# Closing layer norm redivided among engines, with two of the four output stores moved to the ScalarE queue

A Trainium2 kernel in raw Bass, reviewed for correctness before it was run.

## The reference

~~~python
import math
import jax, jax.numpy as jnp
from jax import lax
import numpy as np
D_MODEL = 1024
BATCH = 1
SEQ = 256
DEPTH = 1
N_Q_HEADS = 8
N_KV_HEADS = 4
GQA_GROUP = N_Q_HEADS // N_KV_HEADS
HEAD_DIM = 128
WINDOW = 128
BLOCK = 128
N_HALO = -(-WINDOW // BLOCK)
NEG_INF = -1e30
CONV_CH = D_MODEL
CONV_WIDTH = 31
CONV_PAD = (CONV_WIDTH - 1) // 2
CONV_IN_W = 2 * CONV_CH
Q_W = N_Q_HEADS * HEAD_DIM
KV_W = N_KV_HEADS * HEAD_DIM
GATE_W = 2 * D_MODEL
Q_OFF = CONV_IN_W
K_OFF = Q_OFF + Q_W
V_OFF = K_OFF + KV_W
G_OFF = V_OFF + KV_W
IN_WIDTH = G_OFF + GATE_W
N_GROUPS = 4
EXPERTS_PER_GROUP = 8
N_EXPERTS = N_GROUPS * EXPERTS_PER_GROUP
TOP_K = 2
EXPERT_HIDDEN = D_MODEL // 4
LN_EPS = 1e-5
DEEPNORM_ALPHA = (2.0 * DEPTH) ** 0.25
DEEPNORM_BETA = (8.0 * DEPTH) ** -0.25
kernel_name = "hybrid_conv_swa_hmoe_encoder"
def layer_norm(x, g, b):
    xf = x.astype(jnp.float32)
    mu = xf.mean(-1, keepdims=True)
    var = jnp.square(xf - mu).mean(-1, keepdims=True)
    return ((xf - mu) * lax.rsqrt(var + LN_EPS) * g + b).astype(x.dtype)
def conformer_conv(u, w_dw, b_dw, ln_g, ln_b, w_proj):
    a, gate = jnp.split(u, 2, axis=-1)
    h = a * jax.nn.sigmoid(gate)
    h = lax.conv_general_dilated(
        h, w_dw[:, None, :].astype(h.dtype), window_strides=(1,),
        padding=((CONV_PAD, CONV_PAD),),
        dimension_numbers=("NWC", "WIO", "NWC"),
        feature_group_count=CONV_CH) + b_dw
    h = jax.nn.silu(layer_norm(h, ln_g, ln_b))
    return h @ w_proj
def windowed_gqa(q, k, v, sink, slopes):
    B, S = q.shape[0], q.shape[1]
    nb = S // BLOCK
    span = (2 * N_HALO + 1) * BLOCK
    qb = q.reshape(B, nb, BLOCK, N_KV_HEADS, GQA_GROUP, HEAD_DIM)
    def band(t):
        tp = jnp.pad(t, ((0, 0), (N_HALO * BLOCK, N_HALO * BLOCK), (0, 0), (0, 0)))
        tp = tp.reshape(B, nb + 2 * N_HALO, BLOCK, N_KV_HEADS, HEAD_DIM)
        return jnp.concatenate([tp[:, o:o + nb] for o in range(2 * N_HALO + 1)], axis=2)
    kb, vb = band(k), band(v)
    s = jnp.einsum("bnqhgd,bnshd->bnhgqs", qb, kb,
                   preferred_element_type=jnp.float32) * (HEAD_DIM ** -0.5)
    qi = jnp.arange(BLOCK)[:, None]
    kj = jnp.arange(span)[None, :]
    rel = kj - N_HALO * BLOCK - qi
    kpos = jnp.arange(nb)[:, None, None] * BLOCK - N_HALO * BLOCK + kj
    valid = (jnp.abs(rel) <= WINDOW)[None] & (kpos >= 0) & (kpos < S)
    dist = jnp.abs(rel).astype(jnp.float32)
    alibi = -slopes.reshape(N_KV_HEADS, GQA_GROUP)[:, :, None, None] * dist
    s = jnp.where(valid[None, :, None, None], s + alibi, NEG_INF)
    sk = sink.astype(jnp.float32).reshape(N_KV_HEADS, GQA_GROUP)[:, :, None, None]
    m = jnp.maximum(s.max(-1, keepdims=True), sk)
    p = jnp.exp(s - m)
    p = p / (p.sum(-1, keepdims=True) + jnp.exp(sk - m))
    o = jnp.einsum("bnhgqs,bnshd->bnqhgd", p.astype(v.dtype), vb)
    return o.reshape(B, S, Q_W).astype(q.dtype)
def hierarchical_moe(x, w_rg, b_rg, w_re, b_re, w_gate_up, w_down):
    B, S, D = x.shape
    t = x.reshape(B * S, D)
    g_logits = (t @ w_rg + b_rg).astype(jnp.float32)
    g_prob = jax.nn.softmax(g_logits, axis=-1)
    g_idx = jnp.argmax(g_logits, axis=-1)
    g_w = jnp.take_along_axis(g_prob, g_idx[:, None], axis=-1)
    e_logits = (t @ w_re + b_re).astype(jnp.float32).reshape(-1, N_GROUPS, EXPERTS_PER_GROUP)
    e_in = jnp.take_along_axis(e_logits, g_idx[:, None, None], axis=1)[:, 0]
    e_prob = jax.nn.softmax(e_in, axis=-1)
    top_w, top_i = lax.top_k(e_prob, TOP_K)
    top_w = top_w / top_w.sum(-1, keepdims=True)
    expert_id = g_idx[:, None] * EXPERTS_PER_GROUP + top_i
    weight = g_w * top_w
    comb = (jax.nn.one_hot(expert_id, N_EXPERTS, dtype=jnp.float32) * weight[..., None]).sum(1)
    out = jnp.zeros((B * S, D), jnp.float32)
    for e in range(N_EXPERTS):
        hg, hu = jnp.split(t @ w_gate_up[e], 2, axis=-1)
        out = out + comb[:, e:e + 1] * ((jax.nn.silu(hg) * hu) @ w_down[e])
    return out.astype(x.dtype).reshape(B, S, D)
def setup_inputs(seed: int = 0) -> dict:
    key = jax.random.key(seed)
    ks = jax.random.split(key, 24)
    L, D = DEPTH, D_MODEL
    f32 = jnp.float32
    def nrm(k, shape, scale):
        return jax.random.normal(k, shape, f32) * scale
    x = nrm(ks[0], (BATCH, SEQ, D), 1.0)
    w_in = nrm(ks[1], (L, D, IN_WIDTH), D ** -0.5)
    w_in = w_in.at[:, :, V_OFF:V_OFF + KV_W].multiply(DEEPNORM_BETA)
    return {
        "x": x,
        "w_in": w_in,
        "b_gate": nrm(ks[2], (L, GATE_W), 0.02),
        "w_dw": nrm(ks[3], (L, CONV_WIDTH, CONV_CH), CONV_WIDTH ** -0.5),
        "b_dw": nrm(ks[4], (L, CONV_CH), 0.02),
        "conv_ln_g": 1.0 + nrm(ks[5], (L, CONV_CH), 0.02),
        "conv_ln_b": nrm(ks[6], (L, CONV_CH), 0.02),
        "w_conv_proj": nrm(ks[7], (L, CONV_CH, D), CONV_CH ** -0.5),
        "attn_sink": nrm(ks[8], (L, N_Q_HEADS), 0.5),
        "w_attn_proj": nrm(ks[9], (L, Q_W, D), Q_W ** -0.5),
        "w_out": nrm(ks[10], (L, D, D), D ** -0.5 * DEEPNORM_BETA),
        "ln1_g": 1.0 + nrm(ks[11], (L, D), 0.02),
        "ln1_b": nrm(ks[12], (L, D), 0.02),
        "w_router_group": nrm(ks[13], (L, D, N_GROUPS), D ** -0.5),
        "b_router_group": nrm(ks[14], (L, N_GROUPS), 0.01),
        "w_router_expert": nrm(ks[15], (L, D, N_EXPERTS), D ** -0.5),
        "b_router_expert": nrm(ks[16], (L, N_EXPERTS), 0.01),
        "w_gate_up": nrm(ks[17], (L, N_EXPERTS, D, 2 * EXPERT_HIDDEN), D ** -0.5),
        "w_down": nrm(ks[18], (L, N_EXPERTS, EXPERT_HIDDEN, D), EXPERT_HIDDEN ** -0.5 * DEEPNORM_BETA),
        "ln2_g": 1.0 + nrm(ks[19], (L, D), 0.02),
        "ln2_b": nrm(ks[20], (L, D), 0.02),
    }
def reference(x, w_in, b_gate, w_dw, b_dw, conv_ln_g, conv_ln_b, w_conv_proj, attn_sink,
              w_attn_proj, w_out, ln1_g, ln1_b, w_router_group, b_router_group,
              w_router_expert, b_router_expert, w_gate_up, w_down, ln2_g, ln2_b):
    B, S, _ = x.shape
    slopes = jnp.exp2(-8.0 * jnp.arange(1, N_Q_HEADS + 1, dtype=jnp.float32) / N_Q_HEADS)
    for l in range(DEPTH):
        proj = x @ w_in[l]
        conv_u = proj[..., :Q_OFF]
        q = proj[..., Q_OFF:K_OFF].reshape(B, S, N_Q_HEADS, HEAD_DIM)
        k = proj[..., K_OFF:V_OFF].reshape(B, S, N_KV_HEADS, HEAD_DIM)
        v = proj[..., V_OFF:G_OFF].reshape(B, S, N_KV_HEADS, HEAD_DIM)
        gates = jax.nn.sigmoid(proj[..., G_OFF:] + b_gate[l])
        g_conv, g_attn = gates[..., :D_MODEL], gates[..., D_MODEL:]
        conv_out = conformer_conv(conv_u, w_dw[l], b_dw[l], conv_ln_g[l], conv_ln_b[l], w_conv_proj[l])
        attn_out = windowed_gqa(q, k, v, attn_sink[l], slopes) @ w_attn_proj[l]
        mixed = (g_conv * conv_out + g_attn * attn_out) @ w_out[l]
        x = layer_norm(DEEPNORM_ALPHA * x + mixed, ln1_g[l], ln1_b[l])
        moe = hierarchical_moe(x, w_router_group[l], b_router_group[l], w_router_expert[l],
                               b_router_expert[l], w_gate_up[l], w_down[l])
        x = layer_norm(DEEPNORM_ALPHA * x + moe, ln2_g[l], ln2_b[l])
    return x
_drawn_inputs = setup_inputs
def setup_inputs(seed=0):
    import zlib
    import numpy as np
    out = dict(_drawn_inputs(seed))
    spreads = {}
    factors = {'b_gate': 8.0,
     'b_dw': 7.782,
     'conv_ln_g': 8.0,
     'conv_ln_b': 8.0,
     'attn_sink': 42.046,
     'b_router_group': 5.963,
     'b_router_expert': 17.347,
     'ln2_g': 8.122,
     'ln2_b': 8.38}
    for name, (base, spread) in spreads.items():
        noise = np.random.default_rng([zlib.crc32(name.encode()), seed]).standard_normal(out[name].shape)
        drawn = base * np.exp(spread * noise) if base else spread * noise
        out[name] = __import__('jax').numpy.asarray(drawn.astype(out[name].dtype))
    for name, factor in factors.items():
        out[name] = (out[name] * factor).astype(out[name].dtype)
    return out
~~~

## The kernel before

This version passed the check below.

Parts that the change does not touch are left out, as marked.

~~~python
from contextlib import ExitStack
import concourse.bass as bass
import numpy as np
from concourse import mybir
F32 = mybir.dt.float32
F32R = mybir.dt.float32r
I32 = mybir.dt.int32
ALU = mybir.AluOpType
ACT = mybir.ActivationFunctionType
X_AXIS = mybir.AxisListType.X
P = 128
D = 1024
SEQ = 256
HEADS, KV_HEADS = 8, 4
CONV_WIDTH = 31
PAD = (CONV_WIDTH - 1) // 2
WINDOW = 128
GROUPS, PER_GROUP = 4, 8
EXPERTS = GROUPS * PER_GROUP
HIDDEN = D // 4
LN_EPS = 1e-5
ALPHA = 2.0 ** 0.25
SCALE = float(P) ** -0.5
FAR = 3e32
NEVER = 1e30
NO_LOGIT = -8e30
KT = D // P
TT = SEQ // P
HT = HIDDEN // P
LOGITS = GROUPS + EXPERTS
HALF_ROWS = P // 2
NEEDLES = 8
HALF = 512
ORDER = [c for i in range(KT) for c in (i, KT + i)]
ORDER += list(range(16, 32)) + list(range(40, 48)) + list(range(32, 40))
N_IN = len(ORDER)
B_ATTN, B_CONV, B_OUT = N_IN, N_IN + KT, N_IN + 2 * KT
N_BLOCKS = N_IN + 3 * KT
Q_BLOCK, V_BLOCK, GATE_BLOCK = 16, 28, 32
WARM_START, WARM_ROUTE, WARM_PLACE, WARM_END = 3, 7, 1, 5
RAW = 4
SPLIT = 2
PSUM_PAIRS = 3
DVE_TAPS = KT * CONV_WIDTH
# ... lines 45 to 52 left out
B_MEAN, B_VAR = 44, B_ATTN
B_SILU = 52
B_NORM = 36
OVER_FREE = 61
NATIVE = (0, 1)
# ... lines 58 to 61 left out
WIN = 64
PAIRS = EXPERTS // 2
WINDOWS = SEQ // WIN
ROUTED = 2 * SEQ
SLOTS = 4
GU_N = KT * 2 * HIDDEN
GU_HALF = GU_N // 2
WD_N = HT * D
SLOT_N = GU_N + WD_N
EXTRA, GU_HOMES = SLOTS, SLOTS + 2
LATE, FIRST, WD_HOMES = SLOTS, SLOTS + 2, SLOTS + 4
RING = 3
# ... lines 74 to 83 left out
C_IDENT, C_TRI, C_IOTA = 0, P, 2 * P
C_RANK4 = C_IOTA + ROUTED
C_TOKEN = C_RANK4 + GROUPS
C_END = C_TOKEN + TT
A_BGATE = 0
A_WDW = 16
A_BDW = A_WDW + KT * CONV_WIDTH
A_LNG = A_BDW + KT
A_LNB = A_LNG + KT
A_LN1 = A_LNB + KT
A_END = A_LN1 + 2 * KT
R_BIAS, R_SINK, R_END = 0, LOGITS, LOGITS + HEADS
# ... lines 96 to 107 left out
def encoder_kernel(nc, first, x, consts, dists, chan, rows, w_in, w_attn, w_conv, w_out, ln1, ln2, w_router,
                   w_gate_up, w_down, out):
    with ExitStack() as ctx:
        def sb(name, shape, dt=F32):
            return ctx.enter_context(nc.sbuf_tensor(name, shape, dt))
        def sem(name):
            return ctx.enter_context(nc.semaphore(name))
# ... lines 115 to 193 left out
            h = gu_home_of(e)
            if h < SLOTS:
                return slots[:, h, c * GU_HALF:(c + 1) * GU_HALF]
            return (extra, spare_sb)[h - EXTRA][:, c, :]
        def wd_home(e):
            h = wd_home_of(e)
            if h < SLOTS:
                return slots[:, h, GU_N:SLOT_N]
            if h < FIRST:
                return late_sb[:, h - LATE, :]
            return gates[:, (h - FIRST) * KT:(h - FIRST + 1) * KT, :].rearrange("p a t -> p (a t)")
        def by_row(w):
            return w.rearrange("p (k n) -> p k n", k=HT)
        y_last = kT[:, 2:4, :].rearrange("p a t -> p (a t)")
        scatter_matrix = [w_lo[:, 1, SEQ * i:SEQ * (i + 1)] for i in range(2)]
        xg = [raw[:, i, :].rearrange("p (k n) -> p k n", k=KT) for i in range(2)]
        first_xg = raw[:, 0:2, :].rearrange("p u (k n) -> p k u n", k=KT)
        gat = [gat_sb[:, i, :, :] for i in range(2)]
        swished, h_sb = pT[:, 1, 0, :], pT[:, 1, 1, :]
        warm = pT[:, 0, 0, :]
        hT = kT[:, 0, :].rearrange("p (k n) -> p k n", k=HT)
        std_diagonal = sig[:, 0, P:2 * P]
        tri_r, ones_r, onehot = sums_sb[:, 0, :], sums_sb[:, 1, :], onehot_sb[:]
        info = [info_sb[:, i, :, :] for i in range(2)]
        info_parts = [info_sb[:, i, :, 1:5].rearrange("p t (j n) -> p t j n", n=2) for i in range(2)]
        weight_hi, weight_lo = weight_sb[:, 0, :, :], weight_sb[:, 1, :, :]
        token = [kT[:, 1, 32 + i:33 + i] for i in range(2)]
        weight = [kT[:, 1, 34 + i:35 + i] for i in range(2)]
        both_parts = kT[:, 1, 36:38]
        more_place = kT[:, 1, 40:40 + 2 * TT].rearrange("p (t j) -> p t j", t=TT)
        ident = con[:, C_IDENT:C_IDENT + P]
        tri = con[:, C_TRI:C_TRI + P]
        iota = con[:, C_IOTA:C_IOTA + ROUTED]
        rank4 = con[:, C_RANK4:C_RANK4 + GROUPS]
        bank = [ctx.enter_context(nc.psum_tensor(f"bank{i}", [P, HALF], F32)) for i in range(8)]
        pair_bank = bank[0:3]
        score_bank = bank[6:8]
        t_bank, o_bank = bank[5], [bank[6], bank[7]]
        tap_bank, rstd_bank = bank[3], bank[7]
        mean_bank, var_bank, total_bank = bank[4][:, 0:SEQ], bank[4][:, SEQ:2 * SEQ], bank[4][:].rearrange(
            "p (a t) -> p a t", a=2)
        square_bank = bank[3][:].rearrange("p (a t) -> p a t", a=2)
        out_bank = [bank[3], bank[4], bank[5], bank[6]]
        first_choice = choice_sb[:]
        first_bank = [bank[1], bank[2], bank[3], bank[6]]
# ... lines 239 to 250 left out
        s_con, s_par, s_row, s_xt = (sem(n) for n in ("s_con", "s_par", "s_row", "s_xt"))
        s_ln1, s_ln2, s_wr, s_out = (sem(n) for n in ("s_ln1", "s_ln2", "s_wr", "s_out"))
        raw_loaded = [sem(f"raw_loaded{i}") for i in range(RAW)]
        gu_loaded = [[sem(f"gu_loaded{i}_{c}") for c in range(2)] for i in range(GU_HOMES)]
# ... lines 255 to 275 left out
        dve_step = sem("dve_step")
        ln_var, ln_std, z_shift, x1_hi_done, x1_lo_done = (
            sem(n) for n in ("ln_var", "ln_std", "z_shift", "x1_hi_done", "x1_lo_done"))
        wr_summed, wr_means_done, wr_ready, sums_ready = (
            sem(n) for n in ("wr_summed", "wr_means_done", "wr_ready", "sums_ready"))
        out_done, r_copied, z_done, x1_set = (sem(n) for n in ("out_done", "r_copied", "z_done", "x1_set"))
        r_turned, rT_by_act, rT_by_dve, logits_done = (
            sem(n) for n in ("r_turned", "rT_by_act", "rT_by_dve", "logits_done"))
        parts_done, parts_copied = sem("parts_done"), sem("parts_copied")
        exp_in, router_exp, onehot_done, ranks_done, load_known = (
            sem(n) for n in ("exp_in", "router_exp", "onehot_done", "ranks_done", "load_known"))
        s_dist = sem("s_dist")
        first_built, first_gathered, first_copied = (
            sem(n) for n in ("first_built", "first_gathered", "first_copied"))
        compact_built, gathered, xgT_even, xgT_odd, pads_set = (
            sem(n) for n in ("compact_built", "gathered", "xgT_even", "xgT_odd", "pads_set"))
        xg_ready, gat_built, info_done, info_copied, scatter_built = (
            sem(n) for n in ("xg_ready", "gat_built", "info_done", "info_copied", "scatter_built"))
        gu_half_done, gu_done, swish_done, h_ready, h_turned, hT_copied = (
            sem(n) for n in ("gu_half_done", "gu_done", "swish_done", "h_ready", "h_turned", "hT_copied"))
        down_done, y_hi_done, y_lo_done, scattered = (
            sem(n) for n in ("down_done", "y_hi_done", "y_lo_done", "scattered"))
        more_loaded, more_copied = sem("more_loaded"), sem("more_copied")
        last_done, last_shift, last_z, scaled_z = (
            sem(n) for n in ("last_done", "last_shift", "last_z", "scaled_z"))
        centred_rows, std_turned, offset_added = (sem(n) for n in ("centred_rows", "std_turned", "offset_added"))
        result, result_by_pool, result_by_act = (sem(n) for n in ("result", "result_by_pool", "result_by_act"))
        def from_pair(p, n):
            return not isinstance(p, int) or p >= n
        def is_pair(p, n):
            return isinstance(p, int) and p == n
        def unsplit(p):
            return 0 if isinstance(p, int) else 1
        def ln1_gain(k):
            return par[:, A_LN1 + k:A_LN1 + k + 1]
        def ln1_shift(k):
            return par[:, A_LN1 + KT + k:A_LN1 + KT + k + 1]
        def info_out(p):
            if is_pair(p, 0):
                return turn_bank[:, 0:6]
            return (bank[5] if is_pair(p, 1) else bank[0])[:, 0:6]
        def gu_bank(p):
            return bank[6] if is_pair(p, 1) else bank[0]
        def block_of(b):
            if b < B_ATTN:
                return w_in[ORDER[b]]
            if b < B_CONV:
                return w_attn[b - B_ATTN]
# ... lines 324 to 343 left out
        def _(sp):
# ... lines 345 to 359 left out
            for b in range(3, N_BLOCKS):
# ... lines 361 to 376 left out
                if b == 22:
                    sp.dma_start(xt[:], x.rearrange("(t p) n -> p t n", p=P)).then_inc(s_xt, 16)
                    sp.dma_start(wr, w_router).then_inc(s_wr, 16)
                if b == 26:
# ... lines 381 to 404 left out
                    load_down(e)
            refill(RING)
            refill(RING + 1)
            sp.wait_ge(gathered, KT)
            refill_down(RING)
            refill_down(RING + 1)
            for p in range(RING + 2, PAIRS):
                refill(p)
                refill_down(p)
            sp.wait_ge(gu_done, PAIRS - 2)
            sp.dma_start(ln2_rows, ln2.broadcast_to([P, 2, D])).then_inc(s_ln2, 16)
            sp.wait_ge(load_known, 1)
            load = sp.value_load(load_i[0:1, 0:1], min_val=0, max_val=SEQ)
            with sp.If(load > WIN):
                with sp.Fori(0, EXPERTS) as e:
                    sp.wait_ge(scattered, e * 2 + PAIRS)
                    sp.dma_start(slots[:, 0, 0:GU_N], w_gate_up[e]).then_inc(more_loaded, 16)
                    sp.dma_start(slots[:, 0, GU_N:SLOT_N], w_down[e]).then_inc(more_loaded, 16)
            def store(t, c):
                n = slice(c * HALF, (c + 1) * HALF)
                sp.dma_start(out[t * P:(t + 1) * P, n], xt[:, t, n]).then_inc(s_out, 16)
            sp.wait_ge(result_by_act, 1)
            store(1, 0)
            sp.wait_ge(result, 1)
            store(0, 1)
            sp.wait_ge(result_by_pool, 1)
            store(0, 0)
            sp.wait_ge(result_by_act, 2)
            store(1, 1)
            sp.wait_ge(s_out, 16 * 2 * TT)
        @block.gpsimd
        def _(pool):
            nc.gpsimd.memset(ones[:], 1.0)
            nc.gpsimd.memset(warm, 1.0).then_inc(warm_set, 1)
            nc.gpsimd.memset(h_pad, 0.0).then_inc(consts_set, 2)
            nc.gpsimd.memset(wr_sb[:, KT * LOGITS:], 0.0)
            nc.gpsimd.memset(mean_ones[:], 1.0 / D).then_inc(consts_set, 1)
            nc.gpsimd.memset(eps[:], LN_EPS).then_inc(consts_set, 1)
            def split_lo(b):
                n = splits_before(b)
                for h in range(2):
                    m = slice(h * HALF, (h + 1) * HALF)
                    pool.wait_ge(w_hi_done, 2 * n + h + 1)
                    nc.gpsimd.tensor_tensor(w_lo[:, n % SPLIT, m], raw[:, raw_of(b), m],
                                            w_hi[:, n % SPLIT, m].bitcast(F32), ALU.subtract).then_inc(w_lo_done, 1)
            for b in range(N_BLOCKS):
                if b not in NATIVE:
                    split_lo(b)
            for t in range(TT):
                for c in range(2):
                    m = slice(c * HALF, (c + 1) * HALF)
                    pool.wait_ge(x1_hi_done, 2 * t + c + 1)
                    nc.gpsimd.tensor_tensor(x1_lo[:, t, m], xt[:, t, m], x1_hi[:, t, m].bitcast(F32),
                                            ALU.subtract).then_inc(x1_lo_done, 1)
            pool.wait_ge(x1_lo_done, 2 * TT)
            pool.wait_ge(gat_built, 2)
            pool.wait_ge(load_known, 1)
            pool.wait_ge(s_ln1, 16)
            for t in range(TT):
                nc.gpsimd.tensor_tensor(xt[:, t, :], xt[:, t, :], ln_rows[:, 0, :], ALU.mult).then_inc(x1_set, 1)
            for t in range(TT):
                pool.wait_ge(x1_set, t + 1)
                nc.gpsimd.tensor_tensor(xt[:, t, :], xt[:, t, :], ln_rows[:, 1, :], ALU.add).then_inc(x1_set, 1)
            pool.wait_ge(down_done, 2)
            nc.gpsimd.memset(xgT[:, :, ROUTED:], 0.0).then_inc(pads_set, 1)
            def take_tokens(u, first, second):
                for j, w in enumerate((first, second)):
                    at = pool.value_load(starts[0:1, w[0], w[1]], min_val=0, max_val=ROUTED)
                    ins = nc.gpsimd.tensor_copy(xg[u][:, :, j * WIN:(j + 1) * WIN], xgT[:, :, bass.ds(at, WIN)])
# ... lines 474 to 489 left out
            pool.wait_ge(last_z, 1)
            nc.gpsimd.tensor_tensor(first_half, first_half, ln2_rows[:, 0, 0:HALF], ALU.mult).then_inc(scaled_z, 1)
            pool.wait_ge(scaled_z, 1)
            nc.gpsimd.tensor_tensor(first_half, first_half, ln2_rows[:, 1, 0:HALF], ALU.add).then_inc(result_by_pool, 1)
        @block.scalar
        def _(act):
# ... lines 496 to 508 left out
            def evacuate(q):
                src = pair_bank[q % PSUM_PAIRS]
                act.wait_ge(block_done, 2 * q + 2)
                if q < Q_BLOCK // 2:
                    if q >= 2:
                        act.wait_ge(glu_done, q - 1)
                    nc.scalar.activation(sig[:, q % 2, :], src[:, SEQ:], ACT.Sigmoid).then_inc(sigmoid_done, 1)
                elif V_BLOCK // 2 <= q < GATE_BLOCK // 2:
                    act.wait_ge(block_done, GATE_BLOCK)
# ... lines 518 to 562 left out
            act.wait_ge(warm_set, 1)
            nc.scalar.activation(sig[:, 0, 0:1], warm[:, 0:1], ACT.Sigmoid).then_inc(table_loaded, 1)
            act.wait_ge(table_loaded, 1)
            for k in range(KT):
# ... lines 567 to 570 left out
            for b in range(3, N_BLOCKS):
# ... lines 572 to 600 left out
                if b == B_VAR + 3:
                    act.wait_ge(var_done, 1)
                    act.wait_ge(consts_set, 4)
                    nc.scalar.activation(sig[:, 0, :], var_bank, ACT.Sqrt, bias=eps[:, 0:1]).then_inc(std_done, 1)
                    nc.scalar.activation(mv[:, 0, 3:4], eps[:, 0:1], ACT.Silu)
                if B_SILU <= b < B_SILU + KT // 2:
                    conv_silu(range(2 * (b - B_SILU), 2 * (b - B_SILU) + 2))
            def deviation(t, norms=0):
                act.wait_ge(ln_var, norms + t + 1)
                nc.scalar.activation(mv[:, t, 2:3], mv[:, t, 1:2], ACT.Sqrt, bias=eps[:, 0:1]).then_inc(ln_std, 1)
            def copy_r(n, t, c):
                act.wait_ge(out_done, n + 1)
                nc.scalar.copy(xt[:, t, c * HALF:(c + 1) * HALF], out_bank[2 * t + c][:]).then_inc(r_copied, 1)
            def copy_rT(n, t, c):
                act.wait_ge(r_turned, n + 1)
                nc.scalar.copy(x1T[:, 4 * c:4 * c + 4, t * P:(t + 1) * P],
                               turned_bank[n][:].rearrange("p (a t) -> p a t", a=4)).then_inc(rT_by_act, 1)
            def normalize_rows(t, c):
                act.wait_ge(z_shift, t + 1)
                nc.scalar.activation(xt[:, t, c * HALF:(c + 1) * HALF], xt[:, t, c * HALF:(c + 1) * HALF], ACT.Identity,
                                     scale=mv[:, t, 3:4], bias=mv[:, t, 4:5]).then_inc(z_done, 1)
            def split_x1(t, c):
                m = slice(c * HALF, (c + 1) * HALF)
                nc.scalar.copy(x1_hi[:, t, m], xt[:, t, m]).then_inc(x1_hi_done, 1)
            nc.scalar.activation(sig[:, 0, 0:1], eps[:, 0:1], ACT.Sqrt)
            for n, (t, c) in enumerate(((0, 0), (1, 0), (0, 1), (1, 1))):
# ... lines 627 to 672 left out
            def copy_sorted():
                act.wait_ge(down_done, 2)
                act.wait_ge(x1_set, 2 * TT)
                for k in range(0, KT, 2):
# ... lines 677 to 679 left out
                    if k >= 4:
                        act.wait_ge(xgT_even, k // 2 + 1)
                        nc.scalar.mul(out_bank[k % 4][:], xt[:, k % 4 // 2, 0:HALF], ALPHA).then_inc(sums_by_act, 1)
            def pair(p, u):
                swish(p)
# ... lines 685 to 688 left out
            for c in range(4):
# ... lines 690 to 694 left out
                ins.then_inc(first_copied, 1)
            nc.scalar.activation(sig[:, 0, 0:1], eps[:, 0:1], ACT.Silu)
            swish(0)
            copy_info(0, 0)
            act.wait_ge(info_copied, 1)
            copy_info(1, 1)
            copy_hT(0)
            swish(1)
            split_y_hi(0)
            copy_hT(1)
            copy_sorted()
            copy_info(2, 0)
            split_y_hi(1)
            for p in range(2, PAIRS):
                pair(p, p % 2)
            load = act.value_load(load_i[0:1, 0:1], min_val=0, max_val=SEQ)
            with act.If(load > WIN):
                with act.Fori(0, EXPERTS) as e:
                    for u in range(2):
                        n = e * 2 + (PAIRS + u)
                        copy_info(n, u)
                        swish(n)
                        copy_hT(n)
                        split_y_hi(n)
            deviation(0, TT)
            deviation(1, TT)
            act.wait_ge(last_shift, 1)
            nc.scalar.activation(xt[:, 0, 0:HALF], out_bank[0][:], ACT.Identity, scale=mv[:, 0, 3:4],
                                 bias=mv[:, 0, 4:5]).then_inc(last_z, 1)
            act.wait_ge(ln_std, 2 * TT)
            nc.scalar.mul(std_diagonal, ident, mv[:, 1, 2:3]).then_inc(std_turned, 1)
            for c in range(2):
                act.wait_ge(offset_added, c + 1)
                nc.scalar.mul(xt[:, 1, c * HALF:(c + 1) * HALF], out_bank[2 + c][:],
                              mv[:, 1, 3:4]).then_inc(result_by_act, 1)
        @block.vector
        def _(dve):
            steps = [0]
            def chained(ins):
                steps[0] += 1
                ins.then_inc(dve_step, 1)
                dve.wait_ge(dve_step, steps[0])
            def conv_taps():
                n = 0
                for m in range(0, KT, 2):
                    for tap in range(CONV_WIDTH):
                        for i in (m, m + 1):
                            so_far = tap_bank[:, (i - m) * SEQ:(i - m + 1) * SEQ]
                            dst = acc[:, i, :] if tap == CONV_WIDTH - 1 else so_far
                            w = par[:, A_WDW + i * CONV_WIDTH + tap:A_WDW + i * CONV_WIDTH + tap + 1]
                            if n >= 2:
                                dve.wait_ge(taps_done, n - 1)
                            if tap == 0:
                                ins = nc.vector.tensor_scalar(dst, h_pad[:, i, 0:SEQ], w, par[:, A_BDW + i:A_BDW + i + 1],
                                                              ALU.mult, ALU.add)
                            else:
                                ins = nc.vector.scalar_tensor_tensor(dst, h_pad[:, i, tap:tap + SEQ], w, so_far,
                                                                     ALU.mult, ALU.add)
                            ins.then_inc(taps_done, 1)
                            n += 1
# ... lines 755 to 765 left out
            def sum_tiles():
                while tiles_in[0] < KT and done[0] >= CONV_WIDTH * (tiles_in[0] + 2):
# ... lines 768 to 773 left out
                    if m == KT - 2:
                        nc.vector.tensor_tensor(sig[:], so_far, acc[:, m:m + 2, :], ALU.add).then_inc(summed, 1)
                    else:
                        chained(nc.vector.tensor_tensor(total_bank, so_far, acc[:, m:m + 2, :], ALU.add))
            def center():
                dve.wait_ge(mean_done, 1)
                for m in range(0, KT, 2):
                    nc.vector.tensor_tensor(acc[:, m:m + 2, :], acc[:, m:m + 2, :],
                                            mean_bank.unsqueeze(1).broadcast_to([P, 2, SEQ]),
                                            ALU.subtract).then_inc(centered, 1)
            def sum_squares():
                for m in range(2, KT, 2):
                    dve.wait_ge(squared, m // 2 + 1)
                    so_far = square[:, 0:2, :] if m == 2 else square_bank
                    if m == KT - 2:
                        nc.vector.tensor_tensor(sig[:], so_far, square[:, m:m + 2, :],
                                                ALU.add).then_inc(squares_summed, 1)
                    else:
                        chained(nc.vector.tensor_tensor(square_bank, so_far, square[:, m:m + 2, :], ALU.add))
# ... lines 793 to 799 left out
            def evacuate(q):
# ... lines 801 to 813 left out
                elif q >= B_CONV // 2:
# ... lines 815 to 820 left out
                    dve.wait_ge(attn_gated, m + 1)
                    nc.vector.tensor_tensor(g, g, other, ALU.add).then_inc(merged, 1)
                    dve.wait_ge(m_hi_done, m + 1)
                    nc.vector.tensor_tensor(a_lo[:, 2 * m:2 * m + 2, :], g,
                                            a_hi[:, 2 * m:2 * m + 2, :].bitcast(F32),
                                            ALU.subtract).then_inc(m_lo_done, 1)
            def take_scores(h):
                dve.wait_ge(scores_done, h + 1)
                slope = 2.0 ** (-8.0 * (h + 1) / HEADS)
                nc.vector.scalar_tensor_tensor(prob[:, h, :, :].rearrange("p t n -> p (t n)"), dist, -slope / SCALE,
                                               score_bank[h % 2][:], ALU.mult, ALU.add).then_inc(scores_read, 1)
                if h % 2:
                    dve.wait_ge(scores_read, h + 1)
# ... lines 834 to 842 left out
            def sinks():
                dve.wait_ge(neg_max_done, HEADS // 2)
                nc.vector.tensor_tensor(small[:, 3, :].rearrange("p (h t) -> p h t", h=HEADS),
                                        small[:, 1, :].rearrange("p (h t) -> p h t", h=HEADS),
                                        row[:, R_SINK:R_SINK + HEADS].unsqueeze(2).broadcast_to([P, HEADS, TT]),
                                        ALU.add).then_inc(sink_in, 1)
            def denominators():
                dve.wait_ge(exp_done, HEADS)
                dve.wait_ge(sink_exp, 1)
                chained(nc.vector.tensor_tensor(small[:, 6, :], small[:, 2, :], small[:, 4, :], ALU.add))
                nc.vector.reciprocal(small[:, 7, :], small[:, 6, :]).then_inc(denominators_done, 1)
            def split_o(h):
                dve.wait_ge(o_hi_done, h + 1)
                nc.vector.tensor_tensor(a_lo[:, h, :], o_bank[h % 2][:, 0:SEQ], a_hi[:, h, :].bitcast(F32),
                                        ALU.subtract).then_inc(o_lo_done, 1)
            for k in range(KT):
                dve.wait_ge(x_hi_done, k + 1)
                nc.vector.tensor_tensor(x_lo[:, k, :], xT_raw[:, k, :], x_hi[:, k, :].bitcast(F32),
                                        ALU.subtract).then_inc(x_lo_done, 1)
            for b in range(N_BLOCKS):
                if b == 2:
# ... lines 864 to 897 left out
                if b == B_CONV - 2:
# ... lines 899 to 901 left out
                    nc.vector.tensor_tensor(row[:, R_BIAS:R_BIAS + LOGITS], row[:, R_BIAS:R_BIAS + LOGITS],
                                            wr_bank[:, 1, :], ALU.add).then_inc(wr_ready, 1)
                if b == B_OUT + 2:
                    nc.vector.memset(needles, NO_LOGIT)
# ... lines 906 to 918 left out
                if B_SILU < b <= B_SILU + KT // 2:
                    for i in range(2 * (b - B_SILU - 1), 2 * (b - B_SILU)):
                        dve.wait_ge(silu_done, i + 1)
                        nc.vector.tensor_tensor(x_lo[:, i, :], acc[:, i, :], x_hi[:, i, :].bitcast(F32),
                                                ALU.subtract).then_inc(c_lo_done, 1)
                if b in (B_OUT - 5, B_OUT - 3):
                    t = (b - B_OUT + 5) // 2
# ... lines 926 to 931 left out
            def moments(t, c, values):
                ins = nc.vector.bn_stats(stat[:, t, c, :], values)
                if c:
                    chained(ins)
                    nc.vector.bn_aggr(mv[:, t, 0:2], stat[:, t, :, :]).then_inc(ln_var, 1)
            def inverse(t, norms=0):
                dve.wait_ge(ln_std, norms + t + 1)
                chained(nc.vector.reciprocal(mv[:, t, 3:4], mv[:, t, 2:3]))
            def shift(t, done):
# ... lines 941 to 987 left out
            nc.vector.tensor_tensor(rg[:, 0, :, :], g_log, per_token(rs[:, 0, :], GROUPS),
                                    ALU.subtract).then_inc(exp_in, 1)
            chosen = onehot.bitcast(F32)
            rank = bank[4][:, 0:TT * EXPERTS].rearrange("p (t n) -> p t n", t=TT)
# ... lines 992 to 1048 left out
            def split_y_lo(p):
                for c in range(1 if is_pair(p, PAIRS - 1) else 2):
                    n = slice(c * HALF, (c + 1) * HALF)
                    dve.wait_ge(y_hi_done, 2 * p + (c + 1))
                    nc.vector.tensor_tensor(y_lo[:, n], y_bank[c][:], y_hi[:, n].bitcast(F32),
                                            ALU.subtract).then_inc(y_lo_done, 1)
            def copy_sorted():
                dve.wait_ge(down_done, 2)
                dve.wait_ge(x1_set, 2 * TT)
                for k in range(1, KT, 2):
                    dve.wait_ge(gathered, k + 1)
                    nc.vector.tensor_scalar(xgT[:, k, 0:ROUTED], out_bank[k % 4][:], ln1_gain(k), ln1_shift(k),
                                            ALU.mult, ALU.add).then_inc(xgT_odd, 1)
                    if k >= 4:
                        dve.wait_ge(xgT_odd, k // 2 + 1)
# ... lines 1064 to 1087 left out
            for t in range(TT):
                if t == 0:
                    chained(nc.vector.tensor_reduce(load_f[:], rt[0:1, 9, 0, :], X_AXIS, ALU.max))
                nc.vector.scalar_tensor_tensor(compact[:, t, :], iota, rs[:, 14, t:t + 1], first_choice[:, t, :],
                                               ALU.is_equal, ALU.add).then_inc(compact_built, 1)
            for w in range(WINDOWS + 1):
                nc.vector.tensor_scalar(starts_f[:, w, :], rt[0:1, 9, 1, :], float(WIN * w), float(ROUTED),
                                        ALU.add, ALU.min)
            chained(nc.vector.tensor_copy(load_i[:], load_f[:]))
            nc.vector.tensor_copy(starts[:], starts_f).then_inc(load_known, 1)
# ... lines 1098 to 1108 left out
                pair(p, p % 2)
            with dve.If(load > WIN):
                with dve.Fori(0, EXPERTS) as e:
                    for u in range(2):
                        n = e * 2 + (PAIRS + u)
                        build_more(e, n, u)
                        gate_times_up(n, u)
                        build_scatter(n, u)
                        split_y_lo(n)
                dve.wait_ge(scattered, PAIRS + 2 * EXPERTS)
            dve.wait_ge(last_done, 1)
            moments(0, 0, out_bank[0][:])
            dve.wait_ge(last_done, 2)
            moments(1, 0, out_bank[2][:])
            dve.wait_ge(last_done, 3)
            moments(0, 1, out_bank[1][:])
            dve.wait_ge(scattered, PAIRS)
            moments(1, 1, out_bank[3][:])
            dve.wait_ge(s_ln2, 16)
            inverse(0, TT)
            shift(0, last_shift)
            inverse(1, TT)
            for c in range(2):
                r = out_bank[2 + c][:]
                nc.vector.scalar_tensor_tensor(r, r, mv[:, 1, 0:1], ln2_rows[:, 0, c * HALF:(c + 1) * HALF],
                                               ALU.subtract, ALU.mult).then_inc(centred_rows, 1)
            r = out_bank[1][:]
            chained(nc.vector.scalar_tensor_tensor(r, r, mv[:, 0, 0:1], ln2_rows[:, 0, HALF:], ALU.subtract, ALU.mult))
            nc.vector.scalar_tensor_tensor(xt[:, 0, HALF:], r, mv[:, 0, 3:4], ln2_rows[:, 1, HALF:], ALU.mult,
                                           ALU.add).then_inc(result, 1)
        @block.tensor
        def _(pe):
            mm = nc.tensor.matmul
            def three_products(dst, pairs, first, last, **kw):
                (ah, al), (bh, bl) = pairs
                mm(dst, ah, bh, start=first, stop=False, **kw)
                mm(dst, ah, bl, start=False, stop=False, **kw)
                return mm(dst, al, bh, start=False, stop=last, **kw)
            def column_block(b, hi, lo, tile_ready=None):
                q = b // 2
                dst = pair_bank[q % PSUM_PAIRS][:, (b % 2) * SEQ:(b % 2 + 1) * SEQ]
                if b % 2 == 0 and q >= PSUM_PAIRS:
                    wait_pair_read(pe, q - PSUM_PAIRS)
                n = splits_before(b)
                for k in range(KT):
                    if k % 4 == 0:
                        pe.wait_ge(w_lo_done, 2 * n + k // 4 + 1)
                    if tile_ready is not None:
                        pe.wait_ge(tile_ready, k + 1)
                    w = slice(k * P, (k + 1) * P)
                    ins = three_products(dst, ((w_hi[:, n % SPLIT, w], w_lo[:, n % SPLIT, w]),
                                               (hi[:, k, :], lo[:, k, :])), k == 0, k == KT - 1)
# ... lines 1161 to 1163 left out
            def native_blocks():
                for k in range(KT):
                    pe.wait_ge(s_first[k], 16)
                    for b in NATIVE:
                        ins = mm(pair_bank[0][:, b * SEQ:(b + 1) * SEQ], native_w[:, k, b * P:(b + 1) * P],
                                 xT_raw[:, k, :], start=(k == 0 and b == 0), stop=(k == KT - 1), skip_group_check=True)
                ins.then_inc(block_done, len(NATIVE))
            def value_block(b):
# ... lines 1172 to 1248 left out
            for b in range(B_ATTN, B_CONV):
# ... lines 1250 to 1253 left out
                if b == B_VAR + 3:
                    pe.wait_ge(p_copied, HEADS)
                    pe.wait_ge(wr_summed, 1)
                    mm(wr_bank[:, 0, :], mean_ones[:], wr_sums[:, 0, :], start=True, stop=True)
                    mm(wr_bank[:, 1, :], ones[:], wr_sums[:, 1, :], start=True, stop=True).then_inc(wr_means_done, 1)
            pe.wait_ge(wr_ready, 1)
            for n in (2, 3):
# ... lines 1261 to 1321 left out
            mm(bank[4][:, EXPERTS:TT * EXPERTS], ones_r, onehot[:, 0, :], start=False, stop=True,
               skip_group_check=True).then_inc(ranks_done, 1)
            mm(bank[5][:, 0:EXPERTS], ones_r, onehot[:, 0, :], start=True, stop=False)
            mm(bank[5][:, 0:EXPERTS], ones_r, onehot[:, 1, :], start=False, stop=True).then_inc(ranks_done, 1)
            keep_warm(bank[2][:, 0:SEQ], WARM_PLACE, iota[:, 0:SEQ])
            def gather_first():
# ... lines 1328 to 1449 left out
            pe.wait_ge(xgT_even, KT // 2)
            for c in range(2):
                scatter(0, 0, c)
            for p in range(2, PAIRS):
                pair(p)
            for c in range(2):
                scatter(PAIRS - 1, 1, c)
            load = pe.value_load(load_i[0:1, 0:1], min_val=0, max_val=SEQ)
            with pe.If(load > WIN):
                with pe.Fori(0, EXPERTS) as e:
                    pe.wait_ge(more_loaded, e * 32 + 32)
                    for u in range(2):
                        n = e * 2 + (PAIRS + u)
                        slot_info(n, u)
                        gate_up_more(n, u)
                        turn_h(n)
                        down(n, lambda j: slots[:, 0, GU_N:SLOT_N])
                        for c in range(2):
                            scatter(n, u, c)
            keep_warm(bank[0][:, 0:SEQ], WARM_END, iota[:, 0:SEQ])
            pe.wait_ge(s_ln2, 16)
            pe.wait_ge(std_turned, 1)
            for c in range(2):
                pe.wait_ge(centred_rows, c + 1)
                mm(out_bank[2 + c][:], std_diagonal, ln2_rows[:, 1, c * HALF:(c + 1) * HALF], start=False, stop=True,
                   skip_group_check=True).then_inc(offset_added, 1)
def kernel(x, w_in, b_gate, w_dw, b_dw, conv_ln_g, conv_ln_b, w_conv_proj, attn_sink, w_attn_proj, w_out,
           ln1_g, ln1_b, w_router_group, b_router_group, w_router_expert, b_router_expert, w_gate_up, w_down,
           ln2_g, ln2_b):
    import concourse.bacc as bacc
    from concourse.bass_utils import run_bass_kernel_spmd
    def blocks(w, n):
        return w.reshape(KT, P, n, P).transpose(2, 1, 0, 3).reshape(n, P, KT * P)
    def by_block(w):
        a = blocks(w, N_IN)
        v = w[:, V_BLOCK * P:GATE_BLOCK * P].reshape(KT // 2, 2, P, HALF).transpose(0, 2, 1, 3)
        a[V_BLOCK:GATE_BLOCK] = v.reshape(KT // 2, P, KT * P)
        return a
    def channels(v):
        return v.reshape(KT, P, -1).transpose(1, 0, 2).reshape(P, -1)
    given = {k: np.asarray(v) for k, v in dict(
        x=x, w_in=w_in, b_gate=b_gate, w_dw=w_dw, b_dw=b_dw, g=conv_ln_g, b=conv_ln_b, w_conv=w_conv_proj,
        sink=attn_sink, w_attn=w_attn_proj, w_out=w_out, ln1_g=ln1_g, ln1_b=ln1_b, rg=w_router_group,
        brg=b_router_group, re=w_router_expert, bre=b_router_expert, gu=w_gate_up, wd=w_down, ln2_g=ln2_g,
        ln2_b=ln2_b).items()}
    g = {k: v[0] for k, v in given.items()}
    arrays = {
# ... lines 1497 to 1518 left out
    for name, a in arrays.items():
        sent[f"in_{name}"] = np.ascontiguousarray(a)
        args.append(nc.dram_tensor(f"in_{name}", a.shape, F32, kind="ExternalInput").ap())
    out = nc.dram_tensor("out_x", (SEQ, D), F32, kind="ExternalOutput").ap()
# ... lines 1523 to 1526 left out
~~~

## The change

The tail of the second layer norm is spread more evenly. The quarters (tile 0, half 1) and (tile 1, half 0) now take the path of a DVE centring, a PE matmul that adds std times the shift, and a ScalarE multiply by the inverse, while DVE finishes (tile 1, half 1) itself. A std diagonal is kept for each row tile so that the first quarter can start before tile 1's deviation is known. ScalarE issues the stores of the two quarters it finishes, so SP issues only the other two.

~~~diff
--- before.py
+++ after.py
@@ -211,9 +211,9 @@
         gat = [gat_sb[:, i, :, :] for i in range(2)]
         swished, h_sb = pT[:, 1, 0, :], pT[:, 1, 1, :]
         warm = pT[:, 0, 0, :]
         hT = kT[:, 0, :].rearrange("p (k n) -> p k n", k=HT)
-        std_diagonal = sig[:, 0, P:2 * P]
+        std_diagonal = [sig[:, 0, t * P:(t + 1) * P] for t in range(TT)]
         tri_r, ones_r, onehot = sums_sb[:, 0, :], sums_sb[:, 1, :], onehot_sb[:]
         info = [info_sb[:, i, :, :] for i in range(2)]
         info_parts = [info_sb[:, i, :, 1:5].rearrange("p t (j n) -> p t j n", n=2) for i in range(2)]
         weight_hi, weight_lo = weight_sb[:, 0, :, :], weight_sb[:, 1, :, :]
@@ -298,8 +298,9 @@
         more_loaded, more_copied = sem("more_loaded"), sem("more_copied")
         last_done, last_shift, last_z, scaled_z = (
             sem(n) for n in ("last_done", "last_shift", "last_z", "scaled_z"))
         centred_rows, std_turned, offset_added = (sem(n) for n in ("centred_rows", "std_turned", "offset_added"))
+        last_centred, last_inverse = sem("last_centred"), sem("last_inverse")
         result, result_by_pool, result_by_act = (sem(n) for n in ("result", "result_by_pool", "result_by_act"))
         def from_pair(p, n):
             return not isinstance(p, int) or p >= n
         def is_pair(p, n):
@@ -422,16 +423,12 @@
                     sp.dma_start(slots[:, 0, GU_N:SLOT_N], w_down[e]).then_inc(more_loaded, 16)
             def store(t, c):
                 n = slice(c * HALF, (c + 1) * HALF)
                 sp.dma_start(out[t * P:(t + 1) * P, n], xt[:, t, n]).then_inc(s_out, 16)
-            sp.wait_ge(result_by_act, 1)
-            store(1, 0)
             sp.wait_ge(result, 1)
-            store(0, 1)
+            store(1, 1)
             sp.wait_ge(result_by_pool, 1)
             store(0, 0)
-            sp.wait_ge(result_by_act, 2)
-            store(1, 1)
             sp.wait_ge(s_out, 16 * 2 * TT)
         @block.gpsimd
         def _(pool):
             nc.gpsimd.memset(ones[:], 1.0)
@@ -715,19 +712,31 @@
                         copy_info(n, u)
                         swish(n)
                         copy_hT(n)
                         split_y_hi(n)
+            def std_on_diagonal(t):
+                act.wait_ge(ln_std, TT + t + 1)
+                nc.scalar.mul(std_diagonal[t], ident, mv[:, t, 2:3]).then_inc(std_turned, 1)
+            def by_inverse(n, t, c):
+                act.wait_ge(offset_added, n + 1)
+                nc.scalar.mul(xt[:, t, c * HALF:(c + 1) * HALF], out_bank[2 * t + c][:],
+                              mv[:, t, 3:4]).then_inc(result_by_act, 1)
+            def store(n, t, c):
+                act.wait_ge(result_by_act, n + 1)
+                m = slice(c * HALF, (c + 1) * HALF)
+                nc.scalar.dma_start(out[t * P:(t + 1) * P, m], xt[:, t, m]).then_inc(s_out, 16)
             deviation(0, TT)
-            deviation(1, TT)
+            std_on_diagonal(0)
             act.wait_ge(last_shift, 1)
             nc.scalar.activation(xt[:, 0, 0:HALF], out_bank[0][:], ACT.Identity, scale=mv[:, 0, 3:4],
                                  bias=mv[:, 0, 4:5]).then_inc(last_z, 1)
-            act.wait_ge(ln_std, 2 * TT)
-            nc.scalar.mul(std_diagonal, ident, mv[:, 1, 2:3]).then_inc(std_turned, 1)
-            for c in range(2):
-                act.wait_ge(offset_added, c + 1)
-                nc.scalar.mul(xt[:, 1, c * HALF:(c + 1) * HALF], out_bank[2 + c][:],
-                              mv[:, 1, 3:4]).then_inc(result_by_act, 1)
+            deviation(1, TT)
+            std_on_diagonal(1)
+            by_inverse(0, 0, 1)
+            store(0, 0, 1)
+            act.wait_ge(last_inverse, 1)
+            by_inverse(1, 1, 0)
+            store(1, 1, 0)
         @block.vector
         def _(dve):
             steps = [0]
             def chained(ins):
@@ -1126,17 +1135,21 @@
             moments(1, 1, out_bank[3][:])
             dve.wait_ge(s_ln2, 16)
             inverse(0, TT)
             shift(0, last_shift)
-            inverse(1, TT)
-            for c in range(2):
-                r = out_bank[2 + c][:]
-                nc.vector.scalar_tensor_tensor(r, r, mv[:, 1, 0:1], ln2_rows[:, 0, c * HALF:(c + 1) * HALF],
-                                               ALU.subtract, ALU.mult).then_inc(centred_rows, 1)
-            r = out_bank[1][:]
-            chained(nc.vector.scalar_tensor_tensor(r, r, mv[:, 0, 0:1], ln2_rows[:, 0, HALF:], ALU.subtract, ALU.mult))
-            nc.vector.scalar_tensor_tensor(xt[:, 0, HALF:], r, mv[:, 0, 3:4], ln2_rows[:, 1, HALF:], ALU.mult,
-                                           ALU.add).then_inc(result, 1)
+            def centre(t, c):
+                r = out_bank[2 * t + c][:]
+                return nc.vector.scalar_tensor_tensor(r, r, mv[:, t, 0:1], ln2_rows[:, 0, c * HALF:(c + 1) * HALF],
+                                                      ALU.subtract, ALU.mult)
+            centre(0, 1).then_inc(centred_rows, 1)
+            centre(1, 0).then_inc(centred_rows, 1)
+            centre(1, 1).then_inc(last_centred, 1)
+            dve.wait_ge(ln_std, 2 * TT)
+            nc.vector.reciprocal(mv[:, 1, 3:4], mv[:, 1, 2:3]).then_inc(last_inverse, 1)
+            dve.wait_ge(last_inverse, 1)
+            dve.wait_ge(last_centred, 1)
+            nc.vector.scalar_tensor_tensor(xt[:, 1, HALF:], out_bank[3][:], mv[:, 1, 3:4], ln2_rows[:, 1, HALF:],
+                                           ALU.mult, ALU.add).then_inc(result, 1)
         @block.tensor
         def _(pe):
             mm = nc.tensor.matmul
             def three_products(dst, pairs, first, last, **kw):
@@ -1467,13 +1480,13 @@
                         for c in range(2):
                             scatter(n, u, c)
             keep_warm(bank[0][:, 0:SEQ], WARM_END, iota[:, 0:SEQ])
             pe.wait_ge(s_ln2, 16)
-            pe.wait_ge(std_turned, 1)
-            for c in range(2):
-                pe.wait_ge(centred_rows, c + 1)
-                mm(out_bank[2 + c][:], std_diagonal, ln2_rows[:, 1, c * HALF:(c + 1) * HALF], start=False, stop=True,
-                   skip_group_check=True).then_inc(offset_added, 1)
+            for n, (t, c) in enumerate(((0, 1), (1, 0))):
+                pe.wait_ge(std_turned, t + 1)
+                pe.wait_ge(centred_rows, n + 1)
+                mm(out_bank[2 * t + c][:], std_diagonal[t], ln2_rows[:, 1, c * HALF:(c + 1) * HALF], start=False,
+                   stop=True, skip_group_check=True).then_inc(offset_added, 1)
 def kernel(x, w_in, b_gate, w_dw, b_dw, conv_ln_g, conv_ln_b, w_conv_proj, attn_sink, w_attn_proj, w_out,
            ln1_g, ln1_b, w_router_group, b_router_group, w_router_expert, b_router_expert, w_gate_up, w_down,
            ln2_g, ln2_b):
     import concourse.bacc as bacc
~~~

## The check

The check is the build for the chip, then a run in the instruction-level simulator with its race detector on. The run must end, and the outputs must be finite and agree with the reference within bounds. The ways it can end:

A. it passes
B. a data race: two accesses to the same memory (SBUF, PSUM or DRAM) that nothing orders, a PSUM bank conflict among them
C. a semaphore race: a wait that different increments can meet, or an increment or clear that is not ordered with a wait and can change what the wait sees
D. deadlock or hang: instructions wait on each other for ever, whether the build finds the cycle, the simulator stops, or the run times out
E. NaN or inf turns up in an output or on the way
F. wrong values: finite, but they differ from the reference by more than the check allows
G. a read of memory that was never written or still holds another tile's data, or an access out of bounds
H. the build refuses the kernel: no space, an operand or instruction that the hardware rules do not allow, or a check of the builder such as low-precision accumulation
I. the chip stops the program with an error

## The review, before the run

**Who produces each quarter.** Quarter (0,0) is unchanged: ScalarE, then Pool, then SP `store(0, 0)`. Quarters (0,1) and (1,0) run `centre`, offset matmul, `by_inverse`, ScalarE `store`. Quarter (1,1) is `centre(1, 1)`, a DVE finish with `result`, then SP `store(1, 1)`. All four quarters are written and stored once.

**Semaphore counts.**
- `centred_rows` reaches 1 for (0,1) and 2 for (1,0). PE walks `((0, 1), (1, 0))` and waits for `n + 1`, in the same order.
- `std_turned` is 1 after diagonal 0 and 2 after diagonal 1; PE waits for `t + 1`.
- `offset_added` is met by `by_inverse(0, 0, 1)` at 1 and `by_inverse(1, 1, 0)` at 2, matching PE's order.
- `ln_std` stands at 2 after the first norm, so waits for 3 and 4 match `deviation(0, TT)` and `deviation(1, TT)`.
- `s_out` gets 16 from each of two SP and two ScalarE stores, 64 in all. The only wait is 64, so no subset of increments can meet it, although two queues now feed it.

**Deadlock.** ScalarE's `last_shift` wait needs `deviation(0, TT)`, issued earlier. DVE's wait for `ln_std` at 4 needs `deviation(1, TT)`, which follows `last_z` and needs `ln_var` at 4, already produced by `moments(1, 1, ...)`. PE needs both diagonals and the two centrings, and none of these waits on PE's offsets. No cycle.

**Least trusted place: `mv[:, 1, 0:1]`.** `centre(1, 0)` now runs before DVE waits for tile 1's deviation. The mean comes from a `bn_aggr` that only increments `ln_var`, and DVE does not wait on that value. Between them, `inverse(0, TT)` issues a `chained` reciprocal and waits for it. DVE is in order, so its completion covers the earlier `bn_aggr`. The passing version relies on the same rule: `starts_f` is written without increments, a `chained` copy of `load_i` follows, and `starts_f` is then read.

**The inverses.** `mv[:, 0, 3:4]` is complete before `last_shift`, which ScalarE waits for. `mv[:, 1, 3:4]` is guarded by `last_inverse` on both ScalarE and DVE. The reciprocal itself waits for `ln_std` at 4.

**`sig` reuse.** `std_diagonal[0]` now covers column 0, where ScalarE's table warm-ups write. The visible warm-ups are earlier on ScalarE, and the diagonal waits on `ln_std`, which ScalarE's own later `deviation` increments. No warm-up follows it in the tail. Older PE uses of `sig` belong to the convolution norm. Some hidden alias of columns 1 to 127 remains possible but unlikely.

**PSUM banks.** Quarter (0,1) is bank 4, (1,0) is bank 5, (1,1) is bank 6 and (0,0) is bank 3. Bank 4 goes from DVE to PE through `centred_rows`, then to ScalarE through `offset_added`; bank 5 is the same. Bank 6 stays on DVE after `scattered`, ordered by `last_centred`. Bank 3 is read by ScalarE after `last_shift`. The warm-up matmuls use bank 0. No two engines share a bank unordered.

**Written bits.** The offset matmul uses `start=False`. Bank 4 is an `out_bank` with the same gather, seed and scatter history as banks 5 and 6, which already took this matmul. As the Trainium skill's PSUM page says, vector writes leave those bits alone, so the offset adds to the centred values.

**`xt`.** ScalarE now overwrites `xt[:, 0, HALF:]`, last read when the output banks were seeded. The scatters, `last_done`, `centred_rows` and `offset_added` order that. Each ScalarE store waits for `result_by_act` at `n + 1`.

**Numerics and rules.** The result is ((r − mean)·g + std·b)·(1/std), the form already used for tile 1. Each DVE instruction has one PSUM tensor input, PSUM outputs stay fp32, and a plain store from ScalarE is legal. Two semaphores are added; the total is partly hidden but likely within the 256 on the core, of which some are reserved.

Chances: A 91%, B 3%, C 2%, D 1%, E 0.5%, F 1%, G 0.5%, H 1%, I 0%.

Forecast: A

## The result

The version passed the check. It also gave the right result on a Trainium2 chip.

## Why

The run ended without a race report, and the values agreed in the simulator and on a Trainium2 chip. No runs with a part left out are shown, so each slip below is reasoned from the code and marked not run.

**Tile 1's mean.** `centre(1, 0)` reads `mv[:, 1, 0:1]` before DVE reaches `dve.wait_ge(ln_std, 2 * TT)`. The old order put `inverse(1, TT)` first, and its wait covered the mean through ScalarE. Now the `bn_aggr` of `moments(1, 1, ...)` is followed by `inverse(0, TT)`. Its reciprocal is `chained`, so DVE waits for a later instruction of its own in-order stream. That wait also covers the earlier `bn_aggr`. With no wait at all between the two, the read would rest on issue order alone (not run).

**Tile 1's inverse.** In the old code the reciprocal came before the centrings, so `offset_added` also implied a finished inverse. Now both increments of `centred_rows` come from instructions ahead of the reciprocal, so `offset_added` at 2 says nothing about it. The line `act.wait_ge(last_inverse, 1)` replaces that lost order. Without it, `by_inverse(1, 1, 0)` could read `mv[:, 1, 3:4]` while DVE writes it. The race detector should see this; the stale value would, by the lines printed, be the first norm's inverse, finite and wrong (not run).

**Two diagonals.** ScalarE issues `std_on_diagonal(1)` before `by_inverse(0, 0, 1)`, the first place in this tail where it waits on a semaphore of PE. PE may not yet have read the first diagonal. The list `[sig[:, 0, t * P:(t + 1) * P] for t in range(TT)]` gives each tile 128 columns of its own. Keeping the single old slice would have let ScalarE overwrite weights that PE still needed (not run).

**Order of the quarters.** DVE increments `centred_rows` for (0,1) and then (1,0). PE walks `enumerate(((0, 1), (1, 0)))` and waits for `n + 1`. ScalarE waits for `offset_added` at 1 and 2 in the same order. With PE's tuple swapped, the wait for 1 would cover bank 4 while PE wrote bank 5, which DVE might still be centring (not run).

**Bank 6.** Quarter (1,1) is now finished on DVE. The in-place `centre(1, 1)` increments `last_centred`, and the final instruction waits for it before reading `out_bank[3]`.

**Accumulation.** The offset matmul has `start=False`, so it adds only where the written-bits are set. It moved from banks 5 and 6 to banks 4 and 5. The right values show that bank 4's bits were set as needed. The matmuls that set them lie mostly in lines left out.

**Stores.** Each ScalarE store waits for `result_by_act` at `n + 1`, so the DMA reads `xt` after the multiply has finished. Both queues add 16 per store to `s_out`. The one wait, `sp.wait_ge(s_out, 16 * 2 * TT)`, is 64, the whole total. A smaller wait could have been met by stores from either queue in any mixture (not run).

**No cycle.** In code order, ScalarE issues `deviation(0, TT)` before its wait on `last_shift`. DVE issues `shift(0, last_shift)` before its wait on `ln_std` at 4. ScalarE, which issued the first diagonal before the wait on `last_shift`, then issues `deviation(1, TT)` and the second diagonal before it waits for PE. None of these waits is for work that depends on the waiting instruction.

The evidence does not settle whether the change saves time. It does not show whether both runs took the branch `load > WIN`, nor which of the orderings above is tight in practice.

## On a chip

A simulator pass leaves open whether DVE's same-engine read of `mv[:, 1, 0:1]` is fresh on silicon: the Trainium skill's page on VectorE perf modes reports stale per-partition scalars between consecutive unsynchronised DVE instructions, cured by a semaphore or one intervening instruction. The code has the chained reciprocal between the two, and the chip run gave the right result. How the shared `s_out` behaves with the queues finishing in other orders rests only on the code's single wait for the full 64.

## The review in hindsight

The forecast was right. The step that decided it was the hunt for orders that the old sequence gave for free. The review found that `centre(1, 0)` "now runs before DVE waits for tile 1's deviation" and closed it with the chained reciprocal. It backed this with `starts_f`, where the passing version relies on the same rule. Its counts for `centred_rows`, `std_turned`, `offset_added` and `s_out` match the code.

There are two small gaps. It treats `sig` only as a question of old users of the columns. It never states the hazard that the second diagonal removes: ScalarE writes diagonal 1 before it has waited for PE to read diagonal 0. The two disjoint slices close this, so the verdict did not suffer. It also calls `mv[:, 1, 3:4]` guarded without noting that `offset_added` no longer implies a finished inverse.

## What to carry to other kernels

When a change moves a computation later or earlier, list what the old position ordered silently, and find the new line that orders each item; here `last_inverse` replaced an order that `offset_added` used to carry. When a scratch operand serves two tiles that now overlap, check that each has its own bytes or that the writer waits for the last reader. When DMAs from two queues are in flight together and add to one semaphore, check that the wait is for the full total: a smaller value does not say which of them has landed.
